# A change to a kernel

A Trainium2 kernel in raw Bass. Each change is traced through the code before it is run; then its result is given, and at the end why.

## The inputs

From the reference program:

~~~python
D_MODEL = 1024
BATCH = 1
SEQ = 256
DEPTH = 2
N_EVEN = (DEPTH + 1) // 2
N_ODD = DEPTH // 2
D_PLE = 256
EPS = 1e-6
CONV_GROUPS = 8
CONV_GROUP_DIM = 64
CONV_DIM = CONV_GROUPS * CONV_GROUP_DIM
CONV_WIDTH = 3
GMLP_HEADS = 8
GMLP_HEAD_DIM = 64
GMLP_DIM = GMLP_HEADS * GMLP_HEAD_DIM
GMLP_CHUNK = 128
EVEN_IN = 3 * CONV_DIM + 2 * GMLP_DIM
EVEN_MIX = CONV_DIM + GMLP_DIM
MLA_HEADS = 8
MLA_NOPE = 64
MLA_ROPE = 32
MLA_V = 64
MLA_QK = MLA_NOPE + MLA_ROPE
Q_LORA = 384
KV_LORA = 256
ROPE_THETA = 10000.0
ATTN_BLOCK = 128
MLSTM_HEADS = 4
MLSTM_QK = 64
MLSTM_V = 128
MLSTM_CHUNK = 64
ODD_IN = Q_LORA + KV_LORA + MLA_ROPE + 2 * MLSTM_HEADS * MLSTM_QK + 2 * MLSTM_HEADS * MLSTM_V + 2 * MLSTM_HEADS
ODD_MIX = MLA_HEADS * MLA_V + MLSTM_HEADS * MLSTM_V
D_FF = -(-8 * D_MODEL // (3 * 256)) * 256
DEPTH_2 = 1
N_MIXERS = 4
CONV_WIDTH_2 = 31
HGRN_EXPAND = 128
HGRN_HEADS = D_MODEL // HGRN_EXPAND
HGRN_CHUNK = 64
POOL_WINDOWS = (2, 4, 8, 16)
SB_HEADS = 16
def setup_inputs(seed=0):
    out = dict(first_inputs(seed))
    for name, value in second_inputs(seed + 1).items():
        if name != "x":
            out[name + "_2"] = value
    return out
def setup_inputs(seed=0):
    import zlib
    import numpy as np
    out = dict(_drawn_inputs(seed))
    spreads = {}
    factors = {'g_ple': 4.353,
     'ev_g_v': 3.758,
     'od_g_qa': 8.0,
     'od_g_kva': 8.0,
     'od_g_q': 8.0,
     'od_g_k': 8.0,
     'od_g_mh': 4.839,
     'ada_b_2': 5.266,
     'norm_mix_g_2': 8.0,
     'norm_ffn_g_2': 5.127,
     'conv_b_in_2': 8.0,
     'conv_b_dw_2': 8.0,
     'conv_ln_g_2': 8.0,
     'conv_ln_b_2': 8.0,
     'moe_b_rg_2': 8.0,
     'moe_b_re_2': 22.256}
    for name, (base, spread) in spreads.items():
        noise = np.random.default_rng([zlib.crc32(name.encode()), seed]).standard_normal(out[name].shape)
        drawn = base * np.exp(spread * noise) if base else spread * noise
        out[name] = __import__('jax').numpy.asarray(drawn.astype(out[name].dtype))
    for name, factor in factors.items():
        out[name] = (out[name] * factor).astype(out[name].dtype)
    return out
~~~

## The kernel

This version passes the check below. Parts that the changes do not touch are left out, as marked.

~~~python
from contextlib import ExitStack, contextmanager
import numpy as np
import concourse.bass as bass
from concourse import mybir
F32 = mybir.dt.float32
I32 = mybir.dt.int32
F32R = mybir.dt.float32r
ALU = mybir.AluOpType
ACT = mybir.ActivationFunctionType
AX = mybir.AxisListType
P = 128
D = 1024
S = 256
T = S // P
# ... lines 15 to 46 left out
ITEMS = [("ev_in", 5, 1, 0), ("ev_out", 2, 1, 0), ("ffn0", FF_BLOCKS, 2, 1), ("ple0", 2, 1, 1), ("od_in", 5, 1, 0),
# ... lines 48 to 79 left out
ROWS_A, ROWS_B = {}, {}
# ... lines 81 to 88 left out
N_ROWS_A = sum(c for _, c in ROWS_A.values())
# ... lines 90 to 93 left out
        self.eng, self.sem, self.n = eng, sem, 0
# ... lines 95 to 98 left out
def build(nc, a, out, stop_after=None):
    ctx = ExitStack()
    with ctx:
        def sb(name, shape, dt=F32):
            return ctx.enter_context(nc.sbuf_tensor(name, shape, dt))
        def sem(name):
            return ctx.enter_context(nc.semaphore(name))
# ... lines 106 to 115 left out
        ident = sb("ident", [P, P])
# ... lines 117 to 120 left out
        cols_a = sb("cols_a", [P, P])
# ... lines 122 to 136 left out
        sb("rest", [P, 40])
        ps = ctx.enter_context(nc.psum_tensor("ps", [P, 8, 512], F32))
        def col(name, c, n=1):
            rows, tile = (ROWS_A, cols_a) if name in ROWS_A else (ROWS_B, cols_b)
# ... lines 141 to 146 left out
        with scope() as dense:
# ... lines 148 to 157 left out
            with scope() as st:
                ws_rows = st("ws_rows", [P, GM_HEADS, P])
                p_rows = st("p_rows", [P, 2, T, 256])
                rows_a = st("rows_a", [P, P])
# ... lines 162 to 273 left out
        def per_round(value, it, count):
            return value if it is None else value + count * it
# ... lines 276 to 287 left out
        def piece(name, i, j):
# ... lines 289 to 291 left out
            if name == "ev_in" and i >= 2:
# ... lines 293 to 297 left out
        def split_view(parts, name, i, j):
            v = parts[:, PIECE_AT[name, i, j] % BUFFERS]
            if (name == "ev_in" and i >= 2) or name == "conv_in":
                return v.rearrange("p (k n) -> p k n", k=KC)
            return v if j >= 4 else v[:, 0:2 * width(name, i)]
        def split_hi(act, name, i, j, it=None):
# ... lines 304 to 311 left out
        def split_lo(dve, name, i, j, it=None):
# ... lines 313 to 316 left out
        def split_upto(eng, split, name, i, j, ahead=BUFFERS - 1):
            for at in range(split_done.get(id(eng), 0), min(PIECE_AT[name, i, j] + ahead + 1, len(PIECES))):
                split(eng, *PIECES[at])
                split_done[id(eng)] = at + 1
# ... lines 321 to 331 left out
        def tokens_by_columns(pe, name, i, banks, n=512, rest=None, chunks=None):
            for j in range(4):
                w = [v.rearrange("p (k n) -> p k n", k=2) for v in halves(pe, name, i, j)]
                if j == 2 and rest is not None:
                    rest()
                if chunks is not None:
                    pe.wait_ge(chunks, 2 * (j + 1))
                for kk in range(2):
                    for t in range(T):
                        x = [v[:, 2 * j + kk, t * P:(t + 1) * P] for v in (xT_hi, xT_lo)]
                        last = three_passes(pe, ps[:, banks[t], 0:n], x, [v[:, kk, :] for v in w],
                                            start=(j == 0 and kk == 0), stop=(j == 3 and kk == 1))
                last.then_inc(pieces_used, 1)
        def columns_by_tokens(pe, out, w, norm=None):
            for k in range(KC):
                if norm is not None:
# ... lines 348 to 370 left out
        def weight_stream(sp):
            def wait_split(name, i, j, it):
                sp.wait_ge(piece_ready, per_round(PIECE_AT[name, i, j] + 1, it, FF_ROUND * FF_PIECES))
            def before(part, name, i):
# ... lines 375 to 377 left out
                stage = [row[0] for row in ITEMS if row[2 if part is A else 3] and part.first[row[0]] <= at][-1]
                return stage, at - part.first[stage]
            def load_a(name, i, dst, srcs, it=None):
                stage, k = before(A, name, i)
                if stage is not None:
                    wait_split(stage, k, 3, it)
                for d, src in zip(dst, srcs):
                    sp.dma_start(d, src).then_inc(a_landed[(A.first[name] + i) % SLOTS], 16)
            def load_b(name, i, dst, src, it=None):
                stage, k = before(B, name, i)
                if stage == "od_up":
                    sp.wait_ge(up_used, 1)
                elif stage is not None and stage.startswith("ple"):
                    sp.wait_ge(ple_used, 2 * int(stage[-1]) + k + 1)
                elif stage is not None:
                    wait_split(stage, k, 5, it)
                sp.dma_start(dst, src).then_inc(b_landed[(B.first[name] + i) % SLOTS], 16)
            def columns(name, w, starts):
# ... lines 396 to 406 stand in the diff
                q = a["od_w_q_up"][0].rearrange("(k p) n -> p k n", p=P)
                load_b("od_up", 1, q_up_rows[2], q[:, 2])
                for k in range(2):
                    sp.dma_start(q_up_rows[k], q[:, k]).then_inc(small_landed, 16)
# ... lines 411 to 413 left out
            def ffn(layer):
# ... lines 415 to 418 left out
                def block(n, it):
                    m = n if it is None else n + FF_ROUND * it
# ... lines 421 to 425 left out
                with sp.Fori(0, (FF_BLOCKS - 3) // FF_ROUND) as it:
# ... lines 427 to 436 left out
            columns("ev_in", a["ev_w_in"][0], [2048, 1536, 512, 1024, 0])
# ... lines 438 to 451 left out
            def gate_up(e, it):
                for side, w in enumerate((g, u)):
                    sp.dma_start(gate_up_of(e)[:, side], w[:, per_round(e, it, LOOPED)]).then_inc(gu_landed[e % TILES], 16)
            def down(e, it):
                sp.dma_start(down_of(e).rearrange("p (h c) d -> p h c d", c=2), d[:, per_round(e, it, LOOPED)]
                             ).then_inc(down_landed[e % TILES], 16)
            def next_gate_up(e, it):
                sp.wait_ge(gu_used, per_round(e - TILES + 1, it, LOOPED))
                gate_up(e, it)
            def next_down(e, it):
                sp.wait_ge(down_used, per_round((e - TILES) // 2 + 1, it, LOOPED // 2))
# ... lines 463 to 466 left out
            sp.wait_ge(h_ready, 28)
# ... lines 468 to 472 left out
            with sp.Fori(0, loops) as it:
# ... lines 474 to 486 left out
            sp.wait_ge(gu_used, EXPERTS - 2)
            final.load(sp)
        def rsqrt(dve, own, x, y, t0, t1, done=None, more=None):
            if more is None:
# ... lines 491 to 502 left out
            if done is None:
# ... lines 504 to 506 left out
        def rsqrt_ms(dve, own, n, done=None):
            rsqrt(dve, own, ms[:, 0:n], rs[:, 0:n], rtmp[:, 0, 0:n], rtmp[:, 1, 0:n], done)
        class NormStage:
            squares, made, scaled, turned, hi, ready, whole = (sem("norm_" + n) for n in (
                "squares", "made", "scaled", "turned", "hi", "ready", "whole"))
            def __init__(self, index, gain, shift=None, folded=False, split=True):
                self.index, self.gain, self.shift, self.folded, self.split = index, gain, shift, folded, split
                self.scaled_before = T * sum(1 for i in (0, 6, 7) if i < index)
                self.split_before = KC * index
# ... lines 516 to 531 stand in the diff
                        last = act.activation(hnT[:, c], self.source(c), ACT.Identity, scale=self.gain(c), bias=self.shift(c))
                    last.then_inc(self.whole, 1)
# ... lines 534 to 539 stand in the diff
                        if self.shift is not None and c % 2 == 1:
                            act.activation(hnT[:, c], self.source(c), ACT.Identity, scale=self.gain(c), bias=bias).then_inc(self.hi, 1)
                if self.folded:
                    self.sum_squares(act)
            def sum_squares(self, act):
                if self.in_halves:
                    for half in range(2):
                        if self.index == 7 or half == 1:
                            self.half_squares(act, half)
# ... lines 549 to 557 stand in the diff
                cut = slice(half * 512, (half + 1) * 512)
                for t in range(T):
                    n = 2 * half + t + 1
                    act.wait_ge(h_ready, 4 * self.index - 4 + n)
                    act.activation(xn[:, t, cut], h[:, t, cut], ACT.Square, scale=float(D) ** -0.5,
                                   accum_out=ms[:, n - 1:n]).then_inc(self.squares, 1)
            def dve(self, dve, own, split_ahead=None, gains=None):
                if not self.folded:
                    self.factors(dve, own)
                    dve.wait_ge(self.made, self.index + 1)
# ... lines 568 to 577 stand in the diff
                    if self.shift is not None and not (self.split and c % 2 == 1):
                        whole = dve.tensor_scalar(hnT[:, c], self.source(c), self.gain(c), self.shift(c), ALU.mult, ALU.add)
                        if self.split:
# ... lines 581 to 583 left out
                    if self.split:
                        hi = xT_hi[:, c].bitcast(F32)
                        if self.shift is None:
# ... lines 587 to 590 left out
                        ins.then_inc(self.ready, 1)
                if self.folded:
                    self.factors(dve, own)
            def factors(self, dve, own):
                dve.wait_ge(self.squares, self.squared)
                rsqrt(dve, own, ms[:, 0:T], rstd[:, 0], rtmp[:, 0, 0:T], rtmp[:, 1, 0:T], None if self.folded else self.made,
                      ms[:, T:2 * T] if self.in_halves else None)
                if not self.folded:
                    return
# ... lines 600 to 609 stand in the diff
                        pe.wait_ge(h_ready, 4 * self.index - 2 + 2 * (b // 2))
                    for c in (2 * b, 2 * b + 1):
# ... lines 612 to 620 stand in the diff
            def wait_chunk(self, pe, c):
                pe.wait_ge(self.ready, KC * self.index + c + 1)
            def wait_rest(self, pe):
                pe.wait_ge(self.ready, KC * (self.index + 1))
            def wait_factors(self, eng):
                eng.wait_ge(self.made, self.index + 1)
        class FfnStage:
# ... lines 628 to 643 left out
            def pe(self, pe):
# ... lines 645 to 658 left out
                def turn(n, it):
                    pe.wait_ge(self.hid, self.count(n + 1, it, T))
                    for c in range(2):
                        for t in range(T):
                            last = pe.transpose(ps[:, 2, c * S + t * P:c * S + (t + 1) * P],
                                                ff_hid[:, t, c * P:(c + 1) * P], ident[:])
# ... lines 665 to 685 left out
            def splits(self, eng, split, n, it, which):
                ahead = [(n, 3), (n - 1, 4), (n - 1, 5), (n + 1, 0), (n + 1, 1), (n + 1, 2)]
                if n == FF_BLOCKS - 1:
                    at = PIECE_AT[self.name, n - 1, 5]
                    ahead[3:] = [PIECES[at + 1], PIECES[at + 2], PIECES[at + 3]]
                for q in which:
                    stage, block, j = ahead[q] if len(ahead[q]) == 3 else (self.name,) + ahead[q]
                    if block >= 0:
                        split(eng, stage, block, j, it)
            def act(self, act):
                split_upto(act, split_hi, self.name, 0, 2, ahead=0)
                self.norm.wait_factors(act)
                def step(n, it):
                    self.splits(act, split_hi, n, it, (0, 1, 2))
                    if n >= 1:
                        copy(n - 1, it)
                    self.splits(act, split_hi, n, it, (3,))
                    wait_used(act, self.name, n, 3, it)
                    for t in range(T):
                        act.activation(ff_th[:, t], ps[:, t, 0:BLK], ACT.Tanh, scale=rstd[:, 1, t:t + 1]).then_inc(self.tanh, 1)
                    self.splits(act, split_hi, n, it, (4, 5))
                def copy(n, it):
                    act.wait_ge(self.turned, self.count(n + 1, it))
                    act.copy(ff_hidT_hi[:], ps[:, 2, :].rearrange("p (c s) -> p c s", c=2)).then_inc(self.hidT_hi, 1)
                self.run(act, step)
                self.rest(act, split_hi, copy)
            def rest(self, eng, split, copy):
# ... lines 713 to 715 left out
                split_upto(eng, split, *PIECES[at + 3], ahead=0)
            def dve(self, dve, own):
                split_upto(dve, split_lo, self.name, 0, 2, ahead=0)
# ... lines 719 to 722 left out
                def step(n, it):
                    self.splits(dve, split_lo, n, it, (0,))
                    ada(n, 0, it)
                    self.splits(dve, split_lo, n, it, (1,))
                    ada(n, 1, it)
                    self.splits(dve, split_lo, n, it, (2,))
# ... lines 729 to 731 left out
                    self.splits(dve, split_lo, n, it, (3,))
# ... lines 733 to 740 left out
                    self.splits(dve, split_lo, n, it, (4,))
                    ada(n, 3, it)
                    self.splits(dve, split_lo, n, it, (5,))
                    ada(n, 4, it)
                def copy(n, it):
                    dve.wait_ge(self.hidT_hi, self.count(n + 1, it))
                    dve.tensor_tensor(ff_hidT_lo[:], ps[:, 2, :].rearrange("p (c s) -> p c s", c=2), ff_hidT_hi[:].bitcast(F32),
                                      ALU.subtract).then_inc(self.hidT, 1)
                self.run(dve, step)
                self.rest(dve, split_lo, copy)
# ... lines 751 to 756 left out
        class PleStage:
# ... lines 758 to 760 left out
            def pe(self, pe):
                def up(i):
                    wait_b(pe, self.name, i)
                    q = part_b(self.name, i)[:, 0:2 * 512].rearrange("p (k n) -> p k n", k=2)
                    if i == 1 and self.between is not None:
# ... lines 766 to 771 left out
                tokens_by_columns(pe, self.name, 0, (0, 1), rest=lambda: self.norm.wait_rest(pe))
                up(0)
                if self.between is not None:
                    self.between.pe_sums(pe)
                tokens_by_columns(pe, self.name, 1, (4, 5), rest=lambda: up(1))
            def act(self, act):
                split_upto(act, split_hi, self.name, 0, 2, ahead=0)
                self.norm.wait_factors(act)
                for i in range(2):
                    split_upto(act, split_hi, self.name, i, 3)
                    if i == 1 and self.following is not None:
                        self.following.half_squares(act, 0)
                    wait_used(act, self.name, i, 3)
                    for t in range(T):
                        if i > 0:
                            act.wait_ge(self.used, 2 * (2 * self.layer + i - 1) + t + 1)
                        act.activation(ple_th[:, t], ps[:, 4 * i + t, :], ACT.Tanh,
                                       scale=rstd[:, 1, t:t + 1]).then_inc(self.tanh, 1)
            used = sem("ple_tanh_used")
            def dve(self, dve, own):
                for i in range(2):
                    if i == 1 and self.between is not None:
                        self.between.dve_cols(dve, own)
                    split_upto(dve, split_lo, self.name, i, 3)
                    dve.wait_ge(ple_used, 2 * self.layer + i + 1)
                    for t in range(T):
                        n = 2 * (2 * self.layer + i) + t + 1
                        dve.wait_ge(self.tanh, n)
                        dve.scalar_tensor_tensor(out=ple_a[:, t], in0=ple_th[:, t], scalar=1.0, in1=ps[:, 4 * i + 2 + t, :],
                                                 op0=ALU.add, op1=ALU.mult).then_inc(self.used, 1)
                        dve.wait_ge(self.used, n)
                        o = h[:, t, i * 512:(i + 1) * 512]
                        ins = dve.scalar_tensor_tensor(out=o, in0=ple_a[:, t], scalar=0.5, in1=o, op0=ALU.mult, op1=ALU.add)
                        ins.then_inc(h_ready, 1)
        class SetupStage:
            def __init__(self):
                self.rows_landed = sem("rows_landed")
                self.columns_made = sem("columns_made")
                self.copied = sem("setup_copied")
# ... lines 811 to 817 stand in the diff
                yield g_q[:], a["od_g_q"][0].partition_broadcast(P)
                yield g_k[:], a["od_g_k"][0].partition_broadcast(P)
                yield b_gate[:], a["od_b_gate"][0].partition_broadcast(P)
# ... lines 821 to 830 left out
            def rows(self, rows, tile):
                for name, (at, n) in rows.items():
                    v = a[name]
# ... lines 834 to 848 stand in the diff
                act.copy(wsT[:, 0:4], ps[:, 4, :].rearrange("p (h n) -> p h n", h=4)).then_inc(self.copied, 1)
                act.wait_ge(self.turned, 3)
                act.copy(wsT[:, 4:8], ps[:, 5, :].rearrange("p (h n) -> p h n", h=4)).then_inc(self.copied, 1)
# ... lines 852 to 860 left out
            def pool(self, pool):
                own = Own(pool, self.own_consts)
                own(pool.memset(ident[:], 0.0))
                own(pool.affine_select(out=ident[:], in_=ident[:], compare_op=ALU.not_equal, fill=1.0, base=0,
                                       pattern=[[-1, P]], channel_multiplier=1))
                own(pool.memset(ones[:], 1.0))
                pool.memset(cmask[:], 0.0).then_inc(self.consts, 1)
                pool.wait_ge(self.consts, 1)
# ... lines 869 to 874 left out
                    own(pool.affine_select(out=cmask[:, at:at + P], in_=cmask[:, at:at + P], compare_op=ALU.is_ge,
                                           fill=NEG, base=0, pattern=[[-1, P]], channel_multiplier=1))
                pool.tensor_copy(places, places_i[:])
# ... lines 878 to 885 stand in the diff
                    last = pe.transpose(ps[:, 4 + hd // 4, (hd % 4) * P:(hd % 4 + 1) * P], ws_rows[:, hd], ident[:])
                    if hd % 4 == 3:
                        last.then_inc(self.turned, 1)
                def turn_p(layer, bank):
                    for c in range(2):
                        for t in range(T):
                            last = pe.transpose(ps[:, bank, c * S + t * P:c * S + (t + 1) * P],
                                                p_rows[:, layer, t, c * P:(c + 1) * P], ident[:])
                    last.then_inc(self.turned, 1)
                turn_p(0, 7)
                pe.transpose(ps[:, 6, 0:N_ROWS_B], rows_b[0:N_ROWS_B, :], ident[0:N_ROWS_B, 0:N_ROWS_B])
                for c in range(KC):
                    last = pe.transpose(ps[:, 6, P + c * TAPS:P + (c + 1) * TAPS], dw_rows[:, c * P:(c + 1) * P],
                                        ident[0:TAPS, 0:TAPS])
# ... lines 900 to 903 left out
            def dve_rest(self, dve, own):
                dve.wait_ge(self.copied, 6)
                dve.wait_ge(self.consts, 2)
                own(dve.tensor_tensor(wsT[:], wsT[:], upper[:].unsqueeze(1).to_broadcast([P, GM_HEADS, P]), ALU.mult))
                own(dve.tensor_tensor(fold[:], ident[:, 0:32], ident[:, 32:64], ALU.add))
                for q in (2, 3):
                    own(dve.tensor_tensor(fold[:], fold[:], ident[:, 32 * q:32 * (q + 1)], ALU.add))
# ... lines 911 to 913 left out
        class EvenStage:
            def __init__(self):
# ... lines 916 to 925 left out
                self.y_turned = sem("ev_y_turned")
                self.mixT_ready = sem("ev_mixT_ready")
                self.mix_hi = sem("ev_mix_hi")
# ... lines 929 to 935 stand in the diff
                        pe.wait_ge(self.v_copied, 1)
                    for f in range(4):
                        at = ps[:, (4, 6, 0)[i] + f // 2, (f % 2) * S:(f % 2 + 1) * S]
                        columns_by_tokens(pe, at, halves(pe, "ev_in", 2 + i, f)).then_inc(pieces_used, 1)
# ... lines 940 to 947 left out
                for c in range(4):
                    for t in range(T):
                        at = (c % 2) * S + t * P
                        last = pe.transpose(ps[:, 4 + c // 2, at:at + P], gm_s[:, t, c * P:(c + 1) * P], ident[:])
                last.then_inc(self.y_turned, 1)
                pe.wait_ge(self.mix_split, 2)
                for i in range(2):
                    tokens_by_columns(pe, "ev_out", i, (6 - 2 * i, 7 - 2 * i))
            def act(self, act):
                split_upto(act, split_hi, "ev_in", 0, 3)
                wait_used(act, "ev_in", 0, 3)
                act.copy(gm_v[:], ps[:, 0:2, :]).then_inc(self.v_copied, 1)
                split_upto(act, split_hi, "ev_in", 1, 3)
                wait_used(act, "ev_in", 1, 3)
                act.copy(gm_u[:], ps[:, 2:4, :]).then_inc(self.u_copied, 1)
                setup.act_rest(act)
                split_upto(act, split_hi, "ev_in", 2, 3)
                act.wait_ge(self.v_tanh_in, 1)
                act.activation(gm_t[:], gm_t[:], ACT.Tanh, scale=0.7978845608028654).then_inc(self.v_tanh, 1)
                split_upto(act, split_hi, "ev_in", 3, 3)
                wait_used(act, "ev_in", 3, 3)
                act.copy(ev_x[:], ps[:, 6:8, :].rearrange("p b (c s) -> p (b c) s", c=2)).then_inc(self.x_copied, 1)
                act.wait_ge(self.u_tanh_in, 1)
                act.activation(gm_s[:], gm_s[:], ACT.Tanh, scale=0.7978845608028654).then_inc(self.u_tanh, 1)
                split_upto(act, split_hi, "ev_out", 0, 2, ahead=0)
                act.wait_ge(self.mixT_ready, 1)
                act.copy(xT_hi[:, 0:4, :], mixT[:, 0:4, :]).then_inc(self.mix_hi, 1)
                act.wait_ge(self.y_turned, 1)
                act.copy(xT_hi[:, 4:8, :], ps[:, 4:6, :].rearrange("p b (c s) -> p (b c) s", c=2)).then_inc(self.mix_hi, 1)
                split_upto(act, split_hi, "ev_out", 1, 3)
            def dve(self, dve, own):
# ... lines 979 to 983 left out
                split_upto(dve, split_lo, "ev_in", 0, 3)
                dve.wait_ge(self.v_copied, 1)
                gelu_in(gm_v[:], gm_t[:], self.v_tanh_in)
                split_upto(dve, split_lo, "ev_in", 1, 3)
                dve.wait_ge(self.u_copied, 1)
                gelu_in(gm_u[:], gm_s[:], self.u_tanh_in)
                setup.dve_rest(dve, own)
                split_upto(dve, split_lo, "ev_in", 2, 1)
# ... lines 992 to 995 left out
                split_upto(dve, split_lo, "ev_in", 2, 3)
# ... lines 997 to 1000 left out
                split_upto(dve, split_lo, "ev_in", 3, 1)
# ... lines 1002 to 1005 left out
                split_upto(dve, split_lo, "ev_in", 3, 3)
# ... lines 1007 to 1019 left out
                split_upto(dve, split_lo, "ev_out", 0, 2, ahead=0)
                wait_used(dve, "ev_in", 4, 3)
# ... lines 1022 to 1035 left out
                for i in range(2):
                    split_upto(dve, split_lo, "ev_out", i, 3)
# ... lines 1038 to 1042 left out
        class OddIn:
# ... lines 1044 to 1047 left out
            def pe(self, pe):
                for i in range(5):
                    rest = None
                    if i == 0:
                        rest = lambda: self.norm.wait_rest(pe)
                    elif i == 3:
                        self.up.turn_latents(pe)
                        rest = lambda: self.up.q_products(pe)
                    elif i == 4:
                        pe.wait_ge(self.up.q_copied, 1)
                    tokens_by_columns(pe, "od_in", i, [(2 * i + t) % 8 for t in range(T)], width("od_in", i), rest)
# ... lines 1059 to 1061 left out
            def act(self, act):
                split_upto(act, split_hi, "od_in", 0, 2, ahead=0)
# ... lines 1064 to 1069 left out
                split_upto(act, split_hi, "od_in", 0, 3)
                scaled(0)
                self.up.sines(act)
                split_upto(act, split_hi, "od_in", 1, 3)
# ... lines 1074 to 1076 left out
                split_upto(act, split_hi, "od_in", 2, 3)
# ... lines 1078 to 1080 left out
                split_upto(act, split_hi, "od_in", 3, 3, BUFFERS - 2)
                self.up.copy_q(act)
                split_upto(act, split_hi, "od_in", 3, 3)
                scaled(3)
                split_upto(act, split_hi, "od_in", 4, 3, 0)
                scaled(4)
            def dve(self, dve, own):
# ... lines 1088 to 1094 left out
                split_upto(dve, split_lo, "od_in", 0, 3)
                scaled(0)
                split_upto(dve, split_lo, "od_in", 1, 3)
# ... lines 1098 to 1100 left out
                split_upto(dve, split_lo, "od_in", 2, 3)
                self.up.turn_key(dve, own)
                scaled(2)
                split_upto(dve, split_lo, "od_in", 3, 3, BUFFERS - 2)
                odd_heads.q_squares(dve, own)
                split_upto(dve, split_lo, "od_in", 3, 3)
                scaled(3)
                split_upto(dve, split_lo, "od_in", 4, 3, 0)
# ... lines 1109 to 1116 left out
        class OddUp:
# ... lines 1118 to 1153 left out
            def act(self, act):
                act.wait_ge(self.gate_abs, 1)
                act.activation(lf[:, 0], lf[:, 0], ACT.Exp, scale=-1.0).then_inc(self.exps, 1)
                act.wait_ge(self.exps, 1)
                act.activation(lf[:, 1], lf[:, 0], ACT.Ln, bias=1.0).then_inc(self.exps, 1)
                act.wait_ge(up_used, 1)
                act.copy(od_kv[:].rearrange("p t h d -> p t (h d)").rearrange("p t (a b) -> p (t a) b", a=2),
                         ps[:, 4:8, :]).then_inc(self.kv_copied, 1)
                act.wait_ge(self.mqk_turned, 1)
                act.copy(mqkT[:], ps[:, 2:4, :].rearrange("p b (c s) -> p (b c) s", c=2)).then_inc(self.mqk_freed, 1)
                split_upto(act, split_hi, "od_out", 0, 3, ahead=0)
# ... lines 1165 to 1224 left out
            def turn_latents(self, pe):
                self.z.wait_z(pe, 2)
                pe.wait_ge(self.lat, 2 * T)
                for c in range(5):
                    for t in range(T):
                        at = (c % 2) * S + t * P
                        last = pe.transpose(ps[:, c // 2, at:at + P], lat[:, t, c * P:(c + 1) * P], ident[:])
# ... lines 1232 to 1242 left out
            def pe(self, pe):
# ... lines 1244 to 1252 left out
                for c in range(4):
                    for t in range(T):
                        at = (c % 2) * S + t * P
                        last = pe.transpose(ps[:, 2 + c // 2, at:at + P], od_z[:, t, AT_MQ + c * P:AT_MQ + (c + 1) * P],
                                            ident[:])
                last.then_inc(self.mqk_turned, 1)
        class OddHeads:
# ... lines 1260 to 1320 left out
            def act(self, act):
                for b in range(1, 8, 2):
                    act.wait_ge(self.turned, b + 1)
                    dst = (qT if b < 4 else kT)[0:QK, 2 * (b % 4):2 * (b % 4) + 2, :]
                    act.copy(dst, ps[0:QK, b, :].rearrange("p (h s) -> p h s", h=2))
                stage_end(act)
            def pe(self, pe):
                for b in range(8):
                    ready, src = (self.q_ready, od_q) if b < 4 else (self.k_ready, od_k)
# ... lines 1330 to 1332 left out
                    if b % 4 == 0:
                        pe.wait_ge(ready, T)
                    for hd in range(2):
                        for t in range(T):
                            at = hd * S + t * P
                            last = pe.transpose(ps[0:QK, b, at:at + P], src[:, t, 2 * (b % 4) + hd, :], ident[:])
# ... lines 1339 to 1420 left out
                def copy(hd):
                    act.wait_ge(self.turned, hd + 1)
                    if hd >= 2:
                        act.wait_ge(self.valued, hd - 1)
                    act.copy(probT[:, hd % 2], ps[:, 3 + hd % 2, 0:3 * P]).then_inc(self.probT, 1)
# ... lines 1426 to 1524 left out
        class OddOut:
            def __init__(self):
                self.tanh, self.y, self.turned, self.hi, self.lo = (sem("oo_" + n) for n in ("tanh", "y", "turned", "hi", "lo"))
            def act(self, act):
                mo = od_z[:, :, AT_MO:AT_MI]
                act.activation(od_z[:, :, AT_MV:AT_MO], mo, ACT.Tanh, scale=0.5).then_inc(self.tanh, 1)
                split_upto(act, split_hi, "od_out", 0, 3, ahead=0)
                for b in range(4):
                    act.wait_ge(self.turned, b + 1)
                    act.copy(xT_hi[:, 2 * b:2 * b + 2, :], ps[:, b, :].rearrange("p (c s) -> p c s", c=2)).then_inc(self.hi, 1)
                split_upto(act, split_hi, "od_out", 1, 3)
# ... lines 1536 to 1568 left out
            def pe(self, pe):
# ... lines 1570 to 1576 left out
                def rest():
# ... lines 1578 to 1613 left out
        class ModStage:
# ... lines 1615 to 1633 left out
            def pool(self, pool):
                pool.wait_ge(self.cols, 1)
                norms[6].wait_rest(pool)
# ... lines 1637 to 1653 left out
        class ConformerStage:
# ... lines 1655 to 1672 left out
            def pe(self, pe):
                for c in range(KC):
                    for g in range(2):
                        w = halves(pe, "conv_in", c // 2, 2 * (c % 2) + g)
                        columns_by_tokens(pe, ps[:, c, g * S:(g + 1) * S], w, norms[6] if c == g == 0 else None).then_inc(pieces_used, 1)
# ... lines 1678 to 1698 left out
            def act(self, act):
# ... lines 1700 to 1703 left out
                def diagonals(act, upto):
                    for n in range(made[0], min(upto, len(CONV_PE) * TAPS)):
# ... lines 1706 to 1708 left out
                        act.activation(diag[:, n % DIAGS], ident[:], ACT.Copy, scale=w_dw[:, c, j:j + 1]).then_inc(self.diag_ready, 1)
# ... lines 1710 to 1736 left out
            def dve(self, dve, own):
# ... lines 1738 to 1747 left out
                def convolve(chunks, before, first, last):
                    for j in range(first, last):
                        for at, c in enumerate(chunks):
# ... lines 1751 to 1754 left out
                            else:
                                dve.wait_ge(self.taps, before + len(chunks) * (j - 1) + at + 1)
# ... lines 1757 to 1804 left out
        class RouteStage:
# ... lines 1806 to 1808 left out
            def pe(self, pe):
# ... lines 1810 to 1814 left out
                for b in range(4):
                    for c in range(4):
                        k = (b % 2) * 4 + c
                        last = pe.transpose(ps[:, 4 + b, c * P:(c + 1) * P], hnT[:, k, (b // 2) * P:(b // 2 + 1) * P], ident[:])
# ... lines 1819 to 1826 left out
            def act(self, act):
                for b in range(4):
                    act.wait_ge(self.turned, b + 1)
                    act.copy(xn_rows[:, b // 2, :, (b % 2) * 4:(b % 2 + 1) * 4, :],
                             ps[:, 4 + b, :].rearrange("p (c r q) -> p q c r", c=4, q=KC))
                act.wait_ge(self.tops, 1)
                for t in range(T):
                    last = act.activation(rt[:, 1, t, 0:GROUPS], rt[:, 0, t, 0:GROUPS], ACT.Exp, bias=rts[:, 0, t:t + 1],
                                          accum_out=rts[:, 1, t:t + 1])
                last.then_inc(self.exps, 1)
                act.wait_ge(self.tops, 2)
                act.activation(rts[:, 5], rts[:, 4], ACT.Exp).then_inc(self.exps, 1)
                stage_end(act)
# ... lines 1840 to 1888 left out
        class AllTokens:
# ... lines 1890 to 1905 left out
            def at(value, per_block, it):
                return value if it is None else value + LOOPED * HALVES * per_block * it
            def pe(self, pe):
# ... lines 1909 to 1921 left out
                def turn(n, it):
# ... lines 1923 to 1925 left out
                    for c in range(2):
                        for t in range(T):
                            last = pe.transpose(ps[:, 2, c * S + t * P:c * S + (t + 1) * P],
                                                all_hid[:, n % 2, t].rearrange("p (j c) -> p c j", c=2)[:, c], ident[:])
# ... lines 1930 to 1946 left out
                for b in range(4):
                    for c in (2 * b, 2 * b + 1):
                        for t in range(T):
                            last = pe.transpose(ps[:, b, (c % 2) * S + t * P:(c % 2) * S + (t + 1) * P], xn[:, t, c * P:(c + 1) * P], ident[:])
# ... lines 1951 to 1958 left out
            def act(self, act):
                at = self.at
                def tanh(n, it, t):
                    act.wait_ge(self.gate_up, at(2 * n + t + 1, 2, it))
                    act.activation(all_th[:, t], ps[:, t, 0:BLK], ACT.Tanh, scale=0.5).then_inc(self.tanh, 1)
                def copy(n, it):
                    act.wait_ge(self.turned, at(n + 1, 1, it))
                    act.copy(all_hidT[:], ps[:, 2, :].rearrange("p (c s) -> p c s", c=2)).then_inc(self.hidT, 1)
                def step(n, it):
                    tanh(n, it, 0)
                    copy(n - 1, it)
                    tanh(n, it, 1)
                for b in range(4):
                    act.wait_ge(self.x_turned, b + 1)
                    act.copy(hnT[:, 2 * b:2 * b + 2, :], ps[:, b, :].rearrange("p (c s) -> p c s", c=2)).then_inc(self.xT, 1)
                tanh(0, None, 0)
                tanh(0, None, 1)
                step(1, None)
                self.blocks_in_loop(act, step)
                copy(self.blocks - 1, None)
            def dve(self, dve):
                at = self.at
                def step(n, it):
                    for t in range(T):
                        dve.wait_ge(self.tanh, at(2 * n + t + 1, 2, it))
                        dve.scalar_tensor_tensor(out=all_a[:, t], in0=all_th[:, t], scalar=1.0, in1=ps[:, t, 0:BLK],
                                                 op0=ALU.add, op1=ALU.mult).then_inc(self.half, 1)
                        if n >= 2:
                            dve.wait_ge(self.turned, at(n - 1, 1, it))
                        dve.wait_ge(self.half, at(2 * n + t + 1, 2, it))
                        e = n // HALVES if it is None else n // HALVES + it * LOOPED
                        share = gate_half[:, t, bass.ds(e, 1)]
                        dve.scalar_tensor_tensor(out=all_hid[:, n % 2, t], in0=all_a[:, t], scalar=share,
                                                 in1=ps[:, t, BLK:2 * BLK], op0=ALU.mult,
                                                 op1=ALU.mult).then_inc(self.hid, 1)
                step(0, None)
                step(1, None)
                self.blocks_in_loop(dve, step)
                dve.wait_ge(down_used, EXPERTS // 2)
        class ExpertsStage:
# ... lines 1999 to 2036 left out
            def pe(self, pe):
# ... lines 2038 to 2056 left out
                def turn_shares(p, it):
# ... lines 2058 to 2060 left out
                    for t in range(T):
                        last = pe.transpose(ps[:, 1, t * P:(t + 1) * P], ge_share[:, t], ident[:])
                    last.then_inc(self.share_turned, 1)
                def turn(p, it):
                    pe.wait_ge(self.hid, at(2 * p + 2, it, 2))
                    for e in range(2):
                        for c in range(2):
                            n = (2 * e + c) * P
                            last = pe.transpose(ps[:, 0, n:n + P], ge_hid[:, e].rearrange("p (j c) -> p c j", c=2)[:, c], ident[:])
# ... lines 2070 to 2136 left out
            def dve(self, dve, own):
# ... lines 2138 to 2190 left out
                def through_gate(wait_rest=None):
                    for half in range(2):
                        cut = slice(half * 512, (half + 1) * 512)
                        if half == 1 and wait_rest is not None:
# ... lines 2195 to 2205 left out
        class FinalStage:
# ... lines 2207 to 2210 left out
            def load(self, sp):
                sp.dma_start(f_bc, a["final_g_2"].partition_broadcast(P)).then_inc(self.f_landed, 16)
            def act(self, act):
                for t in range(T):
                    act.wait_ge(moe.over, t + 1)
                    act.activation(xn[:, t], h[:, t], ACT.Square, scale=float(D) ** -0.5,
                                   accum_out=ms[:, t:t + 1]).then_inc(self.squares, 1)
                act.wait_ge(self.rstd, 1)
                act.wait_ge(self.gained, 1)
                act.activation(xn[:, 0], xn[:, 0], ACT.Copy, scale=rs[:, 0:1]).then_inc(self.made[0], 1)
            def dve(self, dve, own):
                dve.wait_ge(self.f_landed, 16)
                dve.wait_ge(self.squares, 1)
                dve.tensor_tensor(xn[:, 0], h[:, 0], f_bc, ALU.mult).then_inc(self.gained, 1)
                dve.wait_ge(self.squares, T)
                rsqrt_ms(dve, own, T, self.rstd)
                dve.wait_ge(self.rstd, 1)
                dve.scalar_tensor_tensor(out=xn[:, 1], in0=h[:, 1], scalar=rs[:, 1:2], in1=f_bc, op0=ALU.mult,
                                         op1=ALU.mult).then_inc(self.made[1], 1)
            def store(self, sp):
                o = out[0].rearrange("(t p) d -> p t d", p=P)
                for t in range(T):
                    sp.wait_ge(self.made[t], 1)
                    sp.dma_start(o[:, t], xn[:, t]).then_inc(out_landed, 16)
                sp.wait_ge(out_landed, 16 * T)
        def idle(eng):
            stage_end(eng)
        setup = SetupStage()
        norms = [NormStage(0, lambda c: col("g_mix", c)),
                 NormStage(1, lambda c: col("g_ffn", c), folded=True),
                 NormStage(2, lambda c: col("g_ple", c), folded=True),
                 NormStage(3, lambda c: col("g_mix", KC + c), folded=True),
                 NormStage(4, lambda c: col("g_ffn", KC + c), folded=True),
                 NormStage(5, lambda c: col("g_ple", KC + c), folded=True),
# ... lines 2245 to 2248 left out
        ffn = [FfnStage(0, norms[1]), FfnStage(1, norms[4])]
        ple = [PleStage(0, norms[2]), PleStage(1, norms[5], mod, norms[6])]
        odd_up = OddUp()
        odd_in = odd_up.z = OddIn(norms[3], odd_up)
        odd_heads, odd_attend, odd_out = OddHeads(odd_up), OddAttend(), OddOut()
        conformer, route, final = ConformerStage(), RouteStage(), FinalStage()
        moe = ExpertsStage()
# ... lines 2256 to 2262 stand in the diff
            norms[2].act(act)
            ple[0].act(act)
            norms[3].act(act, ("od_in", 0, 2))
# ... lines 2266 to 2270 left out
            norms[4].act(act, ("ffn1", 0, 2))
            ffn[1].act(act)
            norms[5].act(act)
            ple[1].act(act)
            norms[6].act(act, ("conv_in", 0, 3), lambda eng: eng.wait_ge(mod.cols, 1))
            conformer.act(act)
            norms[7].act(act)
# ... lines 2278 to 2281 left out
        def _(pool):
            setup.pool(pool)
# ... lines 2284 to 2291 left out
        def _(pe):
            norms[0].pe(pe, setup.pe)
            even.pe(pe)
            norms[1].pe(pe)
            ffn[0].pe(pe)
            norms[2].pe(pe)
            ple[0].pe(pe)
            norms[3].pe(pe)
# ... lines 2300 to 2304 left out
            norms[4].pe(pe)
            ffn[1].pe(pe)
            norms[5].pe(pe)
            ple[1].pe(pe)
            norms[6].pe(pe)
            conformer.pe(pe)
            norms[7].pe(pe)
            route.pe(pe)
            moe.pe(pe)
# ... lines 2314 to 2320 stand in the diff
            norms[2].dve(dve, own)
            ple[0].dve(dve, own)
            norms[3].dve(dve, own, ("od_in", 0, 2))
# ... lines 2324 to 2327 left out
            norms[4].dve(dve, own, ("ffn1", 0, 2))
            ffn[1].dve(dve, own)
            norms[5].dve(dve, own)
            ple[1].dve(dve, own)
            norms[6].dve(dve, own, ("conv_in", 0, 3))
            conformer.dve(dve, own)
            norms[7].dve(dve, own)
# ... lines 2335 to 2338 left out
        def _(sp):
            setup.load_stream(sp)
            weight_stream(sp)
            final.store(sp)
# ... lines 2343 to 2363 left out
~~~

## The check

Each version is built for the chip and then run in the instruction-level simulator with its race detector on. The run must end, and the outputs must be finite and agree with the reference within bounds. A version can fail by a data race, a semaphore race, a deadlock, NaN or inf, wrong values, a read of memory that it has not written, or a refusal by the build. The simulator fills memory that was never written with NaN and refuses most reads of bytes that still belong to an earlier tile.

## Change 1, to the kernel above

~~~diff
--- before.py
+++ after.py
@@ -396,11 +396,13 @@
                 wv = w.rearrange("(k p) n -> p k n", p=P)
                 for i, c in enumerate(starts):
                     if name == "ev_in" and i == 1:
-                        setup.load_rest(sp)
+                        setup.load_rows(sp)
                     if name == "od_in" and i == 2:
                         ups()
                     n = width(name, i)
                     load_a(name, i, [cols8(part_a(name, i, KC * n), n)], [wv[:, :, c:c + n]])
+                    if name == "ev_in" and i == 1:
+                        setup.load_rest(sp)
             def ups():
                 kv = a["od_w_kv_up"][0].rearrange("(k p) n -> p k n", p=P)
                 load_b("od_up", 0, part_b("od_up", 0).rearrange("p (k n) -> p k n", k=2), kv)
@@ -516,16 +518,16 @@
                 self.in_halves = index >= 6
                 self.squared = T * (index + 1 + max(0, index - 5))
             def source(self, c):
-                return ps[:, c // 2, (c % 2) * S:(c % 2 + 1) * S]
+                return ps[:, c // 2 + (4 if self.index == 0 else 0), (c % 2) * S:(c % 2 + 1) * S]
             def act(self, act, split_ahead=None, gains=None):
                 if not self.folded:
                     self.sum_squares(act)
                     act.wait_ge(self.made, self.index + 1)
                     act.activation(xn[:, 0], h[:, 0], ACT.Copy, scale=rstd[:, 0, 0:1]).then_inc(self.scaled, 1)
-                if split_ahead is not None:
-                    split_upto(act, split_hi, *split_ahead, ahead=0)
                 if gains is not None:
                     gains(act)
+                if split_ahead is not None and self.index:
+                    split_upto(act, split_hi, *split_ahead, ahead=0)
                 if not self.split:
                     for c in (2, 3, 6, 7):
                         act.wait_ge(self.turned, 4 * self.index + c // 2 + 1)
@@ -534,6 +536,8 @@
                 else:
                     for c in range(KC):
                         if c % 2 == 0:
+                            if self.index == 0:
+                                split_upto(act, split_hi, *split_ahead, c // 2, ahead=0)
                             act.wait_ge(self.turned, 4 * self.index + c // 2 + 1)
                         bias = 0.0 if self.shift is None else self.shift(c)
                         act.activation(xT_hi[:, c], self.source(c), ACT.Identity, scale=self.gain(c), bias=bias).then_inc(self.hi, 1)
@@ -549,9 +553,9 @@
                     return
                 if self.index:
                     act.wait_ge(h_ready, 4 * self.index)
-                else:
-                    act.wait_ge(setup.h_landed, 16)
                 for t in range(T):
+                    if self.index == 0:
+                        act.wait_ge(setup.h_landed[t], 16)
                     act.activation(xn[:, t], h[:, t], ACT.Square, scale=float(D) ** -0.5,
                                    accum_out=ms[:, t:t + 1]).then_inc(self.squares, 1)
             def half_squares(self, act, half):
@@ -568,10 +572,12 @@
                     dve.tensor_scalar(xn[:, 1], h[:, 1], rstd[:, 0, 1:2], None, ALU.mult).then_inc(self.scaled, 1)
                 if gains is not None:
                     gains(dve)
-                if split_ahead is not None:
+                if split_ahead is not None and self.index:
                     split_upto(dve, split_lo, *split_ahead, ahead=0)
                 for c in range(KC) if self.split else (0, 1, 4, 5):
                     if c % 2 == 0:
+                        if self.index == 0:
+                            split_upto(dve, split_lo, *split_ahead, c // 2, ahead=0)
                         dve.wait_ge(self.turned, 4 * self.index + c // 2 + 1)
                         if self.split:
                             dve.wait_ge(self.hi, KC * self.index + (c + 2 if self.shift is None else 3 * (c // 2 + 1)))
@@ -600,10 +606,10 @@
                 own(dve.tensor_scalar(rstd[:, 1], rstd[:, 0], 0.5, None, ALU.mult))
                 dve.tensor_tensor(rstd[:, 2], rstd[:, 0], rstd[:, 1], ALU.mult).then_inc(self.made, 1)
             def pe(self, pe, gains=None):
+                if gains is not None:
+                    gains(pe)
                 if not self.folded:
                     pe.wait_ge(self.scaled, self.scaled_before + T)
-                if self.index == 0:
-                    pe.wait_ge(setup.consts, 1)
                 src = h if self.folded else xn
                 for b in range(4):
                     if self.folded and b % 2 == 0:
@@ -612,9 +618,7 @@
                         for t in range(T):
                             last = pe.transpose(self.source(c)[:, t * P:(t + 1) * P], src[:, t, c * P:(c + 1) * P], ident[:])
                     last.then_inc(self.turned, 1)
-                if gains is not None:
-                    gains(pe)
-                if self.folded or self.index == 0:
+                if self.folded:
                     pe.wait_ge(self.ready, KC * self.index + KC // 2)
                 elif not self.split:
                     pe.wait_ge(self.whole, 2)
@@ -811,7 +815,7 @@
                 self.consts = sem("consts_made")
                 self.own_consts = sem("consts_under_way")
                 self.turned = sem("setup_turned")
-                self.h_landed = sem("h_landed")
+                self.h_landed = [sem(f"h_landed{t}") for t in range(T)]
             def loads(self):
                 for name, dst in (("ev_g_v", g_v), ("od_g_mh", g_mh)):
                     yield dst[:], a[name][0].rearrange("h d -> (h d)").partition_broadcast(P)
@@ -834,15 +838,18 @@
                     flat = v.rearrange(" ".join("abcd"[:len(v.shape)]) + " -> (" + " ".join("abcd"[:len(v.shape)]) + ")")
                     yield tile[at:at + n, :], flat.rearrange("(c p) -> c p", p=P)
             def load_stream(self, sp):
-                sp.dma_start(h[:], a["x"][0].rearrange("(t p) d -> p t d", p=P)).then_inc(self.h_landed, 16)
-            def load_rest(self, sp):
+                x = a["x"][0].rearrange("(t p) d -> p t d", p=P)
+                for t in range(T):
+                    sp.dma_start(h[:, t], x[:, t]).then_inc(self.h_landed[t], 16)
+            def load_rows(self, sp):
                 for dst, src in self.rows(ROWS_A, rows_a):
                     sp.dma_start(dst, src).then_inc(self.rows_landed, 16)
+            def load_rest(self, sp):
                 for dst, src in self.loads():
                     sp.dma_start(dst, src, allow_slow_non_contiguous=dst.dtype == I32).then_inc(small_landed, 16)
             def act_columns(self, act):
                 act.wait_ge(self.turned, 1)
-                act.copy(cols_a[:, 0:N_ROWS_A], ps[:, 4, 0:N_ROWS_A]).then_inc(self.columns_made, 1)
+                act.copy(cols_a[:, 0:N_ROWS_A], ps[:, 0, 0:N_ROWS_A]).then_inc(self.columns_made, 1)
                 act.wait_ge(self.columns_made, 1)
             def act_rest(self, act):
                 act.wait_ge(self.turned, 2)
@@ -878,8 +885,9 @@
                 pool.tensor_copy(rev[:], rev_i[:])
                 pool.drain().then_inc(self.consts, 1)
             def pe(self, pe):
+                pe.wait_ge(self.consts, 1)
                 pe.wait_ge(self.rows_landed, 16 * len(ROWS_A))
-                pe.transpose(ps[:, 4, 0:N_ROWS_A], rows_a[0:N_ROWS_A, :], ident[0:N_ROWS_A, 0:N_ROWS_A]).then_inc(self.turned, 1)
+                pe.transpose(ps[:, 0, 0:N_ROWS_A], rows_a[0:N_ROWS_A, :], ident[0:N_ROWS_A, 0:N_ROWS_A]).then_inc(self.turned, 1)
             def pe_rest(self, pe):
                 pe.wait_ge(small_landed, SMALL_LANDED)
                 for hd in range(GM_HEADS):
@@ -929,7 +937,7 @@
                 self.mix_split = sem("ev_mix_split")
             def pe(self, pe):
                 for i in range(2):
-                    tokens_by_columns(pe, "ev_in", i, (2 * i, 2 * i + 1), rest=(lambda: norms[0].wait_rest(pe)) if i == 0 else None)
+                    tokens_by_columns(pe, "ev_in", i, (2 * i, 2 * i + 1), chunks=norms[0].ready if i == 0 else None)
                 setup.pe_rest(pe)
                 for i in range(3):
                     if i == 2:
@@ -2256,7 +2264,7 @@
         block = ctx.enter_context(nc.Block())
         @block.scalar
         def _(act):
-            norms[0].act(act, ("ev_in", 0, 3), setup.act_columns)
+            norms[0].act(act, ("ev_in", 0), setup.act_columns)
             even.act(act)
             norms[1].act(act, ("ffn0", 0, 2))
             ffn[0].act(act)
@@ -2314,7 +2322,7 @@
         @block.vector
         def _(dve):
             own = Own(dve, dve_own)
-            norms[0].dve(dve, own, ("ev_in", 0, 3))
+            norms[0].dve(dve, own, ("ev_in", 0))
             even.dve(dve, own)
             norms[1].dve(dve, own, ("ffn0", 0, 2))
             ffn[0].dve(dve, own)
~~~

### Trace

1. The diff in order.
   - `columns`: at `ev_in` i=1 it issues `load_rows`, then `load_a`, then `load_rest`.
   - `source`: norm 0 moves from banks 0-3 to 4-7.
   - `act`: `gains` precedes the piece splits, and norm 0 splits one piece per pair of chunks.
   - `sum_squares`: waits on `h_landed[t]` inside the loop.
   - `dve`: the same per-pair splitting.
   - `pe`: `gains` comes first; the `consts` wait moves out; the `ready` wait after the transposes is gone for index 0.
   - Setup: `h_landed` becomes a list; x is loaded by two DMAs; rows and rest are separate functions; the column transpose moves from bank 4 to bank 0; `consts` is waited on there.
   - `EvenStage.pe`: `rest=wait_rest` becomes `chunks=norms[0].ready`.
   - Calls pass `("ev_in", 0)`.

2. SP order. x half 0, x half 1, `ev_in` 0, the ROWS_A rows, `ev_in` 1, then the small loads. Can a wait inside `load_a` for i=1 hold back something needed to satisfy it? The worst case is a wait on the split of `ev_in` piece 3. That split needs the x halves, the rows and `ev_in` 0, all issued earlier. The small loads are needed by `pe_rest`, which follows `ev_in` 0 and 1 on PE. No cycle is possible here.

3. x halves. ACT waits `h_landed[0]` ≥ 16 before Square of t=0 and `h_landed[1]` ≥ 16 before t=1. Each semaphore has one DMA of 16, so the full count means landed, as the Trainium skill's DMA page requires. DVE reads `h[:, 1]` after `made`, which follows `squares` ≥ 2, which follows both waits. ACT reads `h[:, 0]` on its own queue after its own wait. All printed uses of `h_landed` are renamed.

4. PE start. It waits `consts` ≥ 1, then `rows_landed`, then transposes into `ps[:, 0, 0:N_ROWS_A]` and raises `setup.turned` to 1. The ident writes on Pool go through `own(...)` before `pool.memset(cmask[:], 0.0).then_inc(self.consts, 1)`. The same count previously guarded the norm transposes, which also read `ident`; they now come later on the same queue. The left-out `Own` holds the wait between those Pool instructions, and its body is unchanged.

5. Could ACT and PE block each other? ACT: squares, `made`, scale `xn[:, 0]` (`scaled`), then `act_columns` waiting `setup.turned` ≥ 1. PE reaches that increment with no dependence on ACT. Then PE waits `scaled` ≥ 0+2, one from ACT before `gains` and one from DVE. Both arrive.

6. Bank 0 reuse. ACT copies `cols_a` from bank 0, increments `columns_made` and waits for it. `ev_in` i=0 writes banks 0 and 1. Is that write ordered after the copy? Its first matmul at j=0 follows `pe.wait_ge(chunks, 2)`. `ready` = 2 comes from DVE after `hi` ≥ 2, and ACT raises `hi` only after its `columns_made` wait. The chain copy, hi, ready, matmul closes it. The removed wait `ready` ≥ 4 was the guard for overwriting banks 0-1 when they held norm source; they no longer do.

7. Splits by pair. For c=0, 2, 4, 6 both engines call `split_upto(eng, split, "ev_in", 0, c // 2, ahead=0)`: piece 0, 1, 2, 3. The positional arguments fit name, i, j. `split_done` advances 1, 2, 3, 4. Formerly all four were split before any PE use, so four buffers exist without `pieces_used`. ACT: split_hi 0, turned ≥ 1, hi 1, 2, split_hi 1, and so on. DVE: split_lo 0, turned ≥ 1, hi ≥ 2, ready 1, 2, split_lo 1. DVE only trails ACT, and ACT never waits on DVE within the loop except through buffers that are free. Both progress.

8. Matmul by chunk. With j=0..3 the waits are `ready` ≥ 2, 4, 6, 8, and the operands are chunks 2j and 2j+1 of `xT_hi` and `xT_lo`. `ready` counts one per chunk from one engine in order, for index 0 starting from 0. At c=6 DVE waits `hi` ≥ 8, so chunks 6 and 7 of both tensors are complete at 8. Weight pieces are awaited in `halves`. The `pieces_used` increment stands inside the j loop, as before. Accumulation in banks 0 and 1 starts at j=0, kk=0, and no transpose is issued between its steps, so no foreign `first_mm` clears their bits.

9. Banks 4-7 handover. The norm transposes write b=0..3 into banks 4..7; each bank is read only after `turned` ≥ b+1. `pe_rest` later writes banks 4, 5, 7 and 6, and its printed entry wait is only `small_landed`. Could ACT or DVE still be reading bank 7 of norm 0? PE has already passed `ready` ≥ 8 at j=3 of `ev_in` 0. With gain only, DVE's instruction with the `ready` increment is the source consumer, and ACT's last read raised `hi` to 8, seen by DVE at c=6. All reads end before that point. `ev_in` 1 writes banks 2 and 3, which now have no earlier user at all.

10. Gain columns. ACT reads `col("g_mix", c)` after its own `columns_made` wait. DVE reads it after `hi` ≥ 2. Written before read on both.

11. Side effect on norm 6. `gains` there is `eng.wait_ge(mod.cols, 1)`, now before the `conv_in` splits. Does `mod.cols` need those splits? `dve_cols` runs in `ple[1].dve` at i=1, before the last `h_ready` increments and before norm 6's factors, and its PE part `pe_sums` precedes `ple1` block 1 on PE. ACT has already waited `made` for norm 6, which DVE raises after `dve_cols`. The `cols` increment itself is in a left-out line. DVE's `conv_in` split_lo comes later than `dve_cols`. No cycle is visible.

12. PE tail of `NormStage.pe`. Folded norms keep `ready` ≥ KC*index+4; norms 6 and 7 never took the index-0 branch; no other printed call passes PE `gains`. Legality: the bank 0 transpose has the same shape and fp32 form as in bank 4, and ACT reads PSUM legally. Space does not grow; one extra semaphore is added.

13. Weighing. The riskiest accesses are `pe_rest` overwriting banks 4-7 and the first `ev_in` matmul overwriting bank 0. Both are closed by `pe.wait_ge(chunks, 2 * (j + 1))`, with values 8 and 2 respectively. Nothing printed leaves an unordered access, a short count or a cycle. The residual risk lies in left-out lines of `split_hi`, `halves` and `mod`. The forecast is that the version passes.

Verdict before the run: it passes the check (chance of passing: 88 in 100).

### Result

The version passed the check. It also gave the right result on a Trainium2 chip.

## Why change 1 passed

A near version failed with a data race:

~~~text
PsumBankConflict: PSUM bank conflict (core 0): PE WRITE(ps) and the earlier Activation READ(ps) both use PSUM bank 1, partitions 0-31, and nothing orders them: the earlier instruction is Activation instruction #10 and engine PE is only synchronized with Activation instructions through #7.
Prior Instruction I-69 : ACT Activation out=[dt.float32r@xT_hi_set+768:[[2048, 128], [1, 256]]] in=[dt.float32@ps_set+768:[[4096, 128], [1, 256]], 0, dt.float32@cols_a_set+3:[[128, 128], [1, 1]], 0] func=ActivationFunctionType.Identity  update:S[norm_hi]++1
[cut]
~~~

From that version to this one:

~~~diff
--- before.py
+++ after.py
@@ -519,5 +519,5 @@
                 self.squared = T * (index + 1 + max(0, index - 5))
             def source(self, c):
-                return ps[:, c // 2, (c % 2) * S:(c % 2 + 1) * S]
+                return ps[:, c // 2 + (4 if self.index == 0 else 0), (c % 2) * S:(c % 2 + 1) * S]
             def act(self, act, split_ahead=None, gains=None):
                 if not self.folded:
@@ -850,5 +850,5 @@
             def act_columns(self, act):
                 act.wait_ge(self.turned, 1)
-                act.copy(cols_a[:, 0:N_ROWS_A], ps[:, 4, 0:N_ROWS_A]).then_inc(self.columns_made, 1)
+                act.copy(cols_a[:, 0:N_ROWS_A], ps[:, 0, 0:N_ROWS_A]).then_inc(self.columns_made, 1)
                 act.wait_ge(self.columns_made, 1)
             def act_rest(self, act):
@@ -888,5 +888,5 @@
                 pe.wait_ge(self.consts, 1)
                 pe.wait_ge(self.rows_landed, 16 * len(ROWS_A))
-                pe.transpose(ps[:, 4, 0:N_ROWS_A], rows_a[0:N_ROWS_A, :], ident[0:N_ROWS_A, 0:N_ROWS_A]).then_inc(self.turned, 1)
+                pe.transpose(ps[:, 0, 0:N_ROWS_A], rows_a[0:N_ROWS_A, :], ident[0:N_ROWS_A, 0:N_ROWS_A]).then_inc(self.turned, 1)
             def pe_rest(self, pe):
                 pe.wait_ge(small_landed, SMALL_LANDED)
~~~

The place most easily broken is the first `ev_in` matmul. `pe.wait_ge(chunks, 2 * (j + 1))` lets PE start at `ready` ≥ 2, when only chunks 0 and 1 are known to be done, and with banks (0, 1) it writes bank 1 for t=1. In the near version `source` put norm 0 in banks 0-3, so chunks 2 and 3 were still being read from bank 1. The message shows this: the Activation reads `ps_set+768`, bank 1 column 256, with `cols_a_set+3`, which is chunk 3, and PE was synchronized only through #7, not #10. The PE instruction is not printed; it is likely the j=0, t=1 matmul.

Here `(4 if self.index == 0 else 0)` keeps norm 0 in banks 4-7, so no chunk is read from banks 0-1. The column transpose had to leave bank 4 too: the norm transposes wait only on `scaled`, which ACT raises before `act_columns` copies (failure not run). In bank 0, the chain `columns_made`, `hi`, `ready` precedes the first matmul. `pe_rest` reuses banks 4-7 only after `ready` ≥ 8.

The rule, that two engines may not use one bank and quadrant unordered, comes from the Trainium skill's PSUM page and from the message.

The trace in hindsight. The forecast was right. Step 6 decided it, with step 9: step 6 saw that the removed `ready` ≥ 4 guarded banks 0-1 "when they held norm source", and step 9 closed banks 4-7 through `ready` ≥ 8. Recounted: KC // 2 is 4, chunks 0-3 fill banks 0-1, and `hi` ≥ 8 at c=6 covers ACT's last read. Step 4 rested on the left-out body of `Own`, step 7 inferred the four free buffers, and step 11 left the `mod.cols` increment open. The pass settles, for the simulator run, that these left-out lines bring no deadlock or race; the chip's right result was reported separately.

To carry over. When a single wait for a whole stage becomes a wait per chunk, check which PSUM banks the first early matmul writes against the banks that later chunks are still read from, and recheck any other user of the banks the source moves to.
